# A change to a kernel

A Trainium2 kernel in raw Bass. Each change is traced through the code before it is run; then its result is given, and at the end why.

## The inputs

From the reference program:

~~~python
D_MODEL = 2048
BATCH = 1
SEQ = 512
DEPTH = 1
DEC_BATCH = 1
DEC_SEQ = 32
PAST_LEN = 512
CHUNK = 64
RMS_EPS = 1e-6
GDN_HEADS = 8
GDN_HEAD_DIM = 128
GDN_WIDTH = GDN_HEADS * GDN_HEAD_DIM
GDN_CONV = 4
GDN_CONV_DIM = 3 * GDN_WIDTH
DIFF_HEADS = 8
DIFF_HEAD_DIM = 64
DIFF_V_DIM = 2 * DIFF_HEAD_DIM
DIFF_QK_WIDTH = DIFF_HEADS * 2 * DIFF_HEAD_DIM
DIFF_WIDTH = DIFF_HEADS * DIFF_V_DIM
ATTN_BLOCK = 128
MEM_TOKENS = 256
MEM_HEADS = 4
MEM_HEAD_DIM = D_MODEL // MEM_HEADS
PEER_HEADS = 8
PEER_N_KEYS = 128
PEER_EXPERTS = PEER_N_KEYS * PEER_N_KEYS
PEER_TOPK = 16
PEER_QUERY_DIM = 256
PEER_HALF = PEER_QUERY_DIM // 2
PEER_BLOCK = 128
IN_SIZES = (GDN_CONV_DIM, GDN_WIDTH, GDN_HEADS, GDN_HEADS, DIFF_QK_WIDTH, DIFF_QK_WIDTH, DIFF_WIDTH, D_MODEL, D_MODEL)
IN_COLS = sum(IN_SIZES)
kernel_name = 'hybrid_stream_gdn_diffattn_peer_step'
~~~

The reference program's inputs, by name, type and shape:

~~~text
x_prompt: float32 [1, 512, 2048]
x_sample: float32 [1, 32, 2048]
cache_diff_k: float32 [1, 1, 512, 8, 128]
cache_diff_v: float32 [1, 1, 512, 8, 128]
state_gdn: float32 [1, 1, 8, 128, 128]
state_conv: float32 [1, 1, 3, 3072]
cache_mem_k: float32 [1, 1, 256, 4, 512]
cache_mem_v: float32 [1, 1, 256, 4, 512]
mem_prompt: float32 [1, 256, 2048]
norm_mix_g: float32 [1, 2048]
w_in: float32 [1, 2048, 11280]
gdn_conv_w: float32 [1, 4, 3072]
gdn_a_log: float32 [1, 8]
gdn_dt_bias: float32 [1, 8]
gdn_norm_g: float32 [1, 128]
diff_lambda_q1: float32 [1, 64]
diff_lambda_k1: float32 [1, 64]
diff_lambda_q2: float32 [1, 64]
diff_lambda_k2: float32 [1, 64]
diff_subln_g: float32 [1, 128]
w_branch_a: float32 [1, 1024, 2048]
w_branch_b: float32 [1, 1024, 2048]
w_out: float32 [1, 2048, 2048]
norm_cross_g: float32 [1, 2048]
norm_mem_g: float32 [1, 2048]
w_mq: float32 [1, 2048, 2048]
w_mk: float32 [1, 2048, 2048]
w_mv: float32 [1, 2048, 2048]
w_mo: float32 [1, 2048, 2048]
norm_ffn_g: float32 [1, 2048]
peer_w_q: float32 [1, 2048, 2048]
peer_sub_keys: float32 [1, 8, 2, 128, 128]
peer_u: float32 [1, 16384, 2048]
peer_v: float32 [1, 16384, 2048]
final_norm_g: float32 [2048]
~~~

## The kernel

This version passes the check below. Parts that the changes do not touch are left out, as marked.

~~~python
from contextlib import ExitStack
import numpy as np
import concourse.bass as bass
from concourse import mybir
F32 = mybir.dt.float32
F32R = mybir.dt.float32r
U32 = mybir.dt.uint32
ACT = mybir.ActivationFunctionType
ALU = mybir.AluOpType
AX = mybir.AxisListType
P = 128
D = 2048
KD = D // P
NP_, NS = 512, 32
NT = NP_ + NS
HN = NT // 2
MEM = 256
HEADS = 8
DH = 128
CH = 64
NCH = NP_ // CH
NPAD = NP_ + CH
LEVELS = 6
MH, MD = 4, 512
EPS = 1e-6
NKEY = 128
TOPK = 16
QT = 5
R = 4
TAIL = 128
ND = NT - TAIL
Q_AT = (0, 128, 256, ND, 384)
Q_TAIL = 3
GT = 32
NGT = ND // GT
QUAD = 4
LAM_INIT = 0.2
T_MV, T_MK, T_GDN, T_FILL = 0, 16, 32, 64
T_MERGE, T_OUT, T_MQ, T_MO, T_PQ = 120, 136, 152, 168, 184
N_STREAM = T_PQ
N_FILL, F_GATE = T_MERGE - T_FILL, 24
F_TILE, F_HALF, F_SLOTS = 2 * KD, KD, 4
GDN_FILL = {"c_qb": 8, "c_kv": 16, "d_gu": 4, "d_a": 26, "d_r": (8, 7, 7, 7, 7), "a_x": 4, "d_rr": 9,
            "a_vn": 5, "a_o": 4}
ATT_FILL = {"vt": 4, "a": (8, 11, 13, 16, 15), "aT": 2, "obs": 3}
GDN_UNITS, ATT_UNITS = 128, 80
# ... lines 47 to 50 left out
N_WEIGHTS = T_PQ + 16
E_ROWS, E_V, E_END = 32, 16 + 128, 16 + 128 + 128
N_BLOCKS = NKEY // 8
ROW_B, ROW_C = 16, 24
ROW_D = ROW_C + 4 * NGT
CONST = {}
# ... lines 57 to 61 left out
N_CONST = _n
SMALL = {}
# ... lines 64 to 69 left out
N_SMALL = _n
def program(nc, t):
    with ExitStack() as ctx:
        def sem(name):
            return ctx.enter_context(nc.semaphore(name))
        base = -(-nc.sbuf_base // 32) * 32
        ring = ctx.enter_context(nc.sbuf_tensor("ring", [P, R, D], F32))
        H = ctx.enter_context(nc.sbuf_tensor("H", [P, KD, NT], F32))
        BIG = 2 * KD * NT
        OAB_N = HEADS * NPAD + HEADS * NT
        arena = ctx.enter_context(nc.sbuf_tensor("arena", [P, BIG + OAB_N], F32))
        TMP_N = 7680
        tmp = ctx.enter_context(nc.sbuf_tensor("tmp", [P, TMP_N], F32))
        const = ctx.enter_context(nc.sbuf_tensor("const", [P, N_CONST], F32))
        small = ctx.enter_context(nc.sbuf_tensor("small", [P, N_SMALL], F32))
        lamb = ctx.enter_context(nc.sbuf_tensor("lamb", [P, 8], F32))
        psum = ctx.enter_context(nc.psum_tensor("psum", [P, 8, 512], F32))
        def view(buf, start, *shape):
            n = int(np.prod(shape))
            v = buf[:, start:start + n]
            if len(shape) == 2:
                v = v.rearrange("p (a b) -> p a b", a=shape[0])
            if len(shape) == 3:
                v = v.rearrange("p (a b c) -> p a b c", a=shape[0], b=shape[1])
            return v, start + n
        def cst(name, rows=P):
            o, w = CONST[name]
            return const[0:rows, o:o + w]
        def sml(name):
            o, w = SMALL[name]
            return small[:, o:o + w]
# ... lines 101 to 105 left out
        X, _ = view(arena, 0, KD, NT)
        M, _ = view(arena, KD * NT, KD, NT)
        QKV, qkv_end = view(arena, 0, 3 * HEADS, NPAD)
        OA, _ = view(arena, BIG, HEADS, NPAD)
        OB, _ = view(arena, BIG + HEADS * NPAD, HEADS, NT)
        OC, _ = view(arena, BIG, KD, NT)
# ... lines 112 to 126 left out
        NORMS = ["mem", "mix", "cross", "ffn", "final"]
        def norm_halves(name):
            return [(0, MEM)] if name == "mem" else [(0, HN), (HN, HN)]
        def norm_act(act, name, src, dst):
            m = NORMS.index(name)
            for c in range(4):
                nc.scalar.activation(dst[:, 4 * c:4 * c + 4, :], src[:, 4 * c:4 * c + 4, :],
                                     ACT.Square).then_inc(sq_ready, 1)
            act.wait_ge(ss_ready, m + 1)
            halves = norm_halves(name)
            nc.scalar.activation(root[:, 0:len(halves), 0:halves[0][1]],
                                 psum[:, 4:4 + len(halves), 0:halves[0][1]],
                                 ACT.Sqrt, bias=eps, scale=1.0 / D).then_inc(root_ready, 1)
        def norm_pe(pe, name, dst):
            m = NORMS.index(name)
            for c in range(4):
                pe.wait_ge(sq_ready, 4 * m + c + 1)
                for k in range(4 * c, 4 * c + 4):
                    for b, (o, w) in enumerate(norm_halves(name)):
                        mm = nc.tensor.matmul(psum[:, 4 + b, 0:w], ones, dst[:, k, o:o + w],
                                              start=(k == 0), stop=(k == KD - 1))
            mm.then_inc(ss_ready, 1)
        def norm_dve(dve, name, src, dst, gain, quarter=None):
            m = NORMS.index(name)
            dve.wait_ge(root_ready, m + 1)
# ... lines 152 to 164 left out
        def freed(tile):
            return tile - (N_FILL if tile >= T_MERGE else 0) - 2 - T_MK + 1
# ... lines 167 to 179 left out
        def done(off, i=None, per=None):
            off -= N_FILL if off >= T_MERGE else 0
            return off + 1 if i is None else i * per + (off + 1)
# ... lines 183 to 190 left out
        BG = arena[0:64, a_end:a_end + NPAD]
# ... lines 192 to 228 left out
        def hc(ap, w=CH):
            return ap.rearrange("p (h c) -> p h c", c=w)
        def bW(rows):
            return psum[0:rows, 6:8, :].rearrange("p b (h c) -> p (b h) c", c=DH)
# ... lines 233 to 272 left out
        def hregion(start, a, b):
            return view(H[:, :, :].rearrange("p a b -> p (a b)"), start, a, b)
# ... lines 275 to 289 left out
        AT_RING, AT_H, AT_X = 0, R * D, R * D + KD * NT
        AT_M = AT_X + KD * NT
        AT_OAB = AT_M + KD * NT
        AT_TMP = AT_OAB + OAB_N
        def placed(name, offset, shape, dt=F32R):
            v = nc.alloc_sbuf_tensor_at(name, [P] + list(shape), dt, offset=base + 4 * offset)
            return v[tuple(slice(None) for _ in range(1 + len(shape)))]
        def as_f32(ap):
            return ap.bitcast(F32)
        e_raw = [ring[:, b, :] for b in range(R)]
        e_lo = [placed(f"e_lo{b}", AT_RING + b * D, [D]) for b in range(R)]
        e_hi = [placed(f"e_hi{b}", AT_X + b * D, [D]) for b in range(2)]
# ... lines 302 to 316 left out
        last, e = view(arena, e, 1, NKEY)
        last = last[:, 0, :]
# ... lines 319 to 329 left out
        tiu = ctx.enter_context(nc.sbuf_tensor("tiu", [P, QT, 2 * TOPK], U32))
        selu = ctx.enter_context(nc.sbuf_tensor("selu", [P, 3, QT, TOPK], U32))
        eidx = ctx.enter_context(nc.sbuf_tensor("eidx", [P, P], U32))
        pk = {n: sem("peer_" + n) for n in
              "keys_in qs s sev top gexp sl slT slTe eq g gev gfree hTp hTe idx".split()}
        x_saved, x_back = sem("x_saved"), sem("x_back")
        hid, e = view(tmp, 0, 2, ND)
        slotT, e = view(tmp, e, 3, 4 * P)
        OH = []
# ... lines 339 to 344 left out
        CQ = QUAD * ND
        c_hi = [placed(f"c_hi{b}", AT_TMP + 2 * ND + 2 * b * CQ, [QUAD, ND]) for b in range(2)]
        c_lo = [placed(f"c_lo{b}", AT_TMP + 2 * ND + (2 * b + 1) * CQ, [QUAD, ND]) for b in range(2)]
        assert 2 * ND + 4 * CQ <= TMP_N
        hidv = [view(arena, BIG + 2 * b * CQ, QUAD, ND)[0] for b in range(2)]
        gatv = [view(arena, BIG + (2 * b + 1) * CQ, NGT, QUAD * GT)[0] for b in range(2)]
        assert 4 * CQ <= OAB_N
        pick_v = [view(arena, KD * NT + b * D, 1, D)[0][:, 0, :] for b in range(4)]
        Y = H[:, :, :]
        Z = M
        e_in = [sem(f"e_in{b}") for b in range(R)]
        e_rounded, e_split, e_end = sem("e_rounded"), sem("e_split"), sem("e_end")
        h_made, h_rounded, h_split = sem("h_made"), sem("h_rounded"), sem("h_split")
        q_free, hid_free, hid_ready = sem("q_free"), sem("hid_free"), sem("hid_ready")
# ... lines 359 to 361 left out
        hidv_in, gatv_in = [sem(f"hidv_in{b}") for b in range(2)], [sem(f"gatv_in{b}") for b in range(2)]
        c_ready, c_rounded, c_split = sem("c_ready"), sem("c_rounded"), sem("c_split")
        y_full, y_free, y_out = sem("y_full"), sem("y_free"), sem("y_out")
        def upto(count, reg=None, per=0):
            return count if reg is None else reg * per + count
        def tail_slots(r):
            if r < ROW_C:
                return range(0)
            if r < ROW_D:
                return range((r - ROW_C) * 3 // 2, (r - ROW_C + 1) * 3 // 2)
            done = 6 * NGT
            return range(min(TAIL, done + (r - ROW_D) * 6 // 5), min(TAIL, done + (r - ROW_D + 1) * 6 // 5))
        def tail_two(r):
            return [*tail_slots(r), *tail_slots(r + 1)]
        ROW_DOTS = max(r for r in range(NKEY) if len(tail_slots(r)))
        block = ctx.enter_context(nc.Block())
        @block.sync
        def _(sp):
# ... lines 380 to 386 left out
            def next_tile(i, k):
                return t["weights"][bass.ds(i * R + k, 1)].rearrange("o p n -> p (o n)")
            with sp.Fori(1, T_FILL // R + 1) as i:
                for k in range(R):
                    sp.wait_ge(tile_done, i * R + (k - R + 1))
                    sp.dma_start(ring[:, k, :], next_tile(i, k)).then_inc(w_full[k], 16)
            for tile in range(T_FILL + R, T_MERGE + R):
                sp.wait_ge(fill_full, 2 * (tile - R - T_FILL + 1))
                sp.dma_start(ring[:, tile % R, :], t["weights"][tile]).then_inc(w_full[tile % R], 16)
            with sp.Fori(T_MERGE // R + 1, N_STREAM // R) as i:
                for k in range(R):
                    sp.wait_ge(tile_done, i * R + (k - R + 1 - N_FILL))
                    sp.dma_start(ring[:, k, :], next_tile(i, k)).then_inc(w_full[k], 16)
            def load(n, src, reg=None, per=0):
                if reg is None and n < R:
                    sp.wait_ge(tile_done, N_STREAM - N_FILL - R + n + 1)
                else:
                    sp.wait_ge(e_end, upto(n - R + 1, reg, per))
                sp.dma_start(e_raw[n % R], src).then_inc(e_in[n % R], 16)
            def queries_and_rows(reg=None):
                for j in range(2):
                    query = t["weights"][T_PQ + j] if reg is None else \
                        t["weights"][bass.ds(reg * 2 + (T_PQ + j), 1)].rearrange("o p n -> p (o n)")
                    row = t["uT"][j] if reg is None else \
                        t["uT"][bass.ds(reg * 2 + j, 1)].rearrange("o p n -> p (o n)")
                    load(2 * j, query, reg, 4)
                    load(2 * j + 1, row, reg, 4)
            queries_and_rows()
            with sp.Fori(1, ROW_B // 2) as i:
                queries_and_rows(i)
            for r in range(ROW_B, NKEY - 8):
                load(r + 16, t["uT"][r])
            for b in range(2):
                sp.wait_ge(g_out[b], 16 * ((NGT + 1 - b) // 2))
            def load_quad(k):
                b = k % 2
                sp.wait_ge(hid_out[1], 16 * (QUAD // 2) * (k + 1))
                sp.wait_ge(hid_out[0], 16 * (QUAD // 2) * (k + 1))
                if k >= 2:
                    sp.wait_ge(c_split, k - 1)
                sp.dma_start(hidv[b], t["hid"][QUAD * k:QUAD * k + QUAD].rearrange("r p n -> p r n"))\
                    .then_inc(hidv_in[b], 16)
                sp.dma_start(gatv[b], t["gates"][:, :, QUAD * k:QUAD * k + QUAD, :].rearrange("t p r n -> p t (r n)"))\
                    .then_inc(gatv_in[b], 16)
            for k in range(2):
                load_quad(k)
            for r in range(NKEY - 8, NKEY):
                load(r + 16, t["uT"][r])
            for B in range(N_BLOCKS):
                for half in range(2):
                    for p in range(4):
                        m = 4 * B + p
                        cols = slice(half * D // 2, (half + 1) * D // 2)
                        n = E_V + 8 * B + 4 * half + p
                        sp.wait_ge(e_end, n - R + 1)
                        sp.dma_start(e_raw[n % R].rearrange("p (r n) -> p r n", r=2),
                                     t["v"][2 * m:2 * m + 2, :, cols].rearrange("r p n -> p r n"))\
                            .then_inc(e_in[n % R], 16)
                    if B < N_BLOCKS - 1:
                        load_quad(2 * B + 2 + half)
            sp.wait_ge(norm_ready, len(NORMS))
            sp.dma_start(t["y"], Z).then_inc(y_out, 16)
            sp.wait_ge(y_out, 16)
        @block.gpsimd
        def _(pool):
            nc.gpsimd.memset(xp[:, :, 0:3], 0.0).then_inc(zeroed, 1)
            for g in range(4):
                pool.wait_ge(staged, g + 1)
                pool.dma_start(t["mem_v"][:, :, g * 512:(g + 1) * 512], stage[g % 2]).then_inc(stage_out[g % 2], 16)
            for k in range(KD):
                pool.wait_ge(staged, 4 + k + 1)
                pool.dma_start(t["mem_k"][k], stage[k % 2][:, 0, 0:MEM]).then_inc(stage_out[k % 2], 16)
            pool.wait_ge(norm_ready, 2)
            nc.gpsimd.memset(QKV[:, :, NT:NPAD], 0.0)
            nc.gpsimd.memset(OA[:, :, NT:NPAD], 0.0)
            nc.gpsimd.memset(BG, 0.0)
            pool.drain().then_inc(zeroed, 1)
            pool.wait_ge(ba_done, 1)
            nc.gpsimd.memset(Sp, 0.0).then_inc(zeroed, 1)
            pool.wait_ge(conv_done, 3 * HEADS)
            pool.wait_ge(qk_done, HEADS)
            pool.dma_start(t["conv_state"], conv_out).then_inc(outs, 16)
            pool.wait_ge(s["d_s"], NCH)
            pool.dma_start(t["state_p"], Sp).then_inc(outs, 16)
            pool.wait_ge(outs, 32)
            pool.dma_start(Sp, t["state_in"]).then_inc(state_in, 16)
            pool.wait_ge(s["d_s"], NCH + 1)
            pool.dma_start(t["state_s"], Sp).then_inc(outs, 16)
            def rows_of(h):
                for j, src in enumerate((t["q_rows"], t["k_rows"], t["v_rows"])):
                    pool.dma_start(rows[h % 2][:, j, :], src[h]).then_inc(rows_in[h % 2], 16)
            def cache_of(h):
                pool.dma_start(kc, t["cache_k"][h]).then_inc(at["cache_in"], 16)
                pool.dma_start(vc, t["cache_v"][h]).then_inc(at["cache_in"], 16)
# ... lines 481 to 497 left out
            pool.dma_start(X, t["xT"]).then_inc(x_again, 16)
            with pool.Fori(0, KD // 2) as i:
                for b in range(2):
                    src = t["gate_in"][:, bass.ds(i * 2 + b, 1)].rearrange("g o p n -> p (g o) n")
                    pool.wait_ge(merged, i * 2 + (b + 1))
                    pool.dma_start(gate2[b], src).then_inc(gate_in[b], 16)
            for b in range(2):
                pool.wait_ge(stage_out[b], 16 * 10)
            with pool.Fori(0, MH) as h:
                srcs = [t["mem_k"][bass.ds(h * 4, 4)].rearrange("c p n -> p c n"),
                        t["cmem_k"][bass.ds(h * 4, 4)].rearrange("c p n -> p c n"),
                        t["mem_v"][:, :, bass.ds(h * MD, MD)],
                        t["cmem_v"][:, :, bass.ds(h * MD, MD)]]
                pool.wait_ge(ca["qfree"], h + 1)
                for dst, src in zip((mkp, mks, mvp, mvs), srcs):
                    pool.dma_start(dst, src).then_inc(ca_kv, 16)
            pool.wait_ge(x_done, 2)
            pool.dma_start(t["x_mid"], X).then_inc(x_saved, 16)
# ... lines 516 to 518 left out
            def save_hid(r, reg=None, per=0):
                dst = t["hid"][r] if reg is None else \
                    t["hid"][bass.ds(reg * per + r, 1)].rearrange("o p n -> p (o n)")
                pool.wait_ge(hid_ready, upto(r + 1, reg, per))
                pool.dma_start(dst, hid[:, r % 2, :]).then_inc(hid_out[r % 2], 16)
            with pool.Fori(0, ROW_C // 2) as i:
                for q in range(2):
                    save_hid(q, i, 2)
            pool.wait_ge(pk["idx"], 1)
            def take_u(k):
                if k >= 2:
                    pool.wait_ge(dotted, k - 1)
                pool.indirect_dma_start(pick_u[k % 2], None, t["u"], bass.IndirectOffsetOnAxis(eidx[:, k:k + 1], 0))\
                    .then_inc(u_picked[k % 2], 16)
            for r in range(ROW_C, NKEY):
                for k in tail_slots(r + 1) if r > ROW_C else tail_two(r):
                    take_u(k)
                save_hid(r)
                if r < ROW_D and r % 4 == 3:
                    g = (r - ROW_C) // 4
                    pool.wait_ge(pk["gev"], g + 1)
                    pool.dma_start(t["gates"][g], Gs[g % 2]).then_inc(g_out[g % 2], 16)
            pool.wait_ge(e_end, E_V)
            pool.dma_start(Y, t["x_mid"]).then_inc(x_back, 16)
            experts = t["v"].rearrange("r p n -> (r p) n")
            for k in range(TAIL):
# ... lines 545 to 549 left out
        def _(pe):
            pe.wait_ge(consts_in, 32)
            def wait_first(semaphore, value):
                pe.wait_ge(semaphore, value)
                pe.sem_inc(pe_turn, 1)
# ... lines 555 to 597 left out
            def fill(u, units):
                for u in range(u, u + units):
# ... lines 600 to 603 left out
                    if k == 0 and half >= 2:
                        pe.wait_ge(fill_free, half - 1)
                    b = half % 2
                    mm = nc.tensor.matmul(psum[:, b, 0:HN], ring[:, tile % R, k * P:(k + 1) * P],
# ... lines 608 to 611 left out
            def gdn_block(c, u):
# ... lines 613 to 680 left out
                pe.wait_ge(s["a_o"], one)
                nc.tensor.matmul(bG, ones, sqo, start=True, stop=True).then_inc(s["p_oss"], 1)
                return u
            pe.wait_ge(qk_done, HEADS)
# ... lines 685 to 807 left out
            pe.wait_ge(ca["oev"], 2 + 16)
            with pe.Fori(0, 4) as i:
                for k in range(4):
                    gemm_tile(pe, (i, 4, T_MO + k), OC)
            norm_pe(pe, "ffn", H)
            for k in range(KD):
                if k % 4 == 0:
                    pe.wait_ge(h_made, k // 4 + 1)
                mm = nc.tensor.transpose(psum[:, 4 + k // 4, (k % 4) * P:(k % 4 + 1) * P], H[:, k, ND:NT], ident)
                if k % 4 == 3:
                    mm.then_inc(pk["hTp"], 1)
            def split_products(n, c):
                w_hi, w_lo = e_hi[n % 2][:, c * P:(c + 1) * P], e_lo[n % R][:, c * P:(c + 1) * P]
                return (w_hi, h_hi), (w_hi, h_lo), (w_lo, h_hi)
            def query_tile(n, j, reg):
                pe.wait_ge(e_split, upto(n + 1, reg, 4))
                pe.wait_ge(q_free, upto(j + 1, reg, 2))
                for c in range(KD):
                    if reg is None and j == 0 and c % 4 == 0:
                        pe.wait_ge(h_split, c // 4 + 1)
                    for i, (w, h) in enumerate(split_products(n, c)):
                        for b in range(2):
                            mm = nc.tensor.matmul(psum[:, b, 0:HN], w, h[:, c, b * HN:(b + 1) * HN],
                                                  start=(c == 0 and i == 0), stop=(c == KD - 1 and i == 2))
                mm.then_inc(e_end, 1)
            def row_tile(n, r, reg=None, per=0, rows=0):
                pe.wait_ge(e_split, upto(n + 1, reg, per))
                pe.wait_ge(hid_free, upto(r + 1, reg, rows))
                for c in range(KD):
                    for i, (w, h) in enumerate(split_products(n, c)):
                        mm = nc.tensor.matmul(psum[:, 2 + r % 2, 0:ND], w, h[:, c, 0:ND],
                                              start=(c == 0 and i == 0), stop=(c == KD - 1 and i == 2))
                mm.then_inc(e_end, 1)
            def scores(j, reg):
                key = skT[:, j, :] if reg is None else skT[:, bass.ds(reg * 2 + j, 1), :].rearrange("p o n -> p (o n)")
                pe.wait_ge(pk["qs"], upto(j + 1, reg, 2))
                pe.wait_ge(pk["sev"], upto(j + 1, reg, 2))
                for q in range(QT):
                    rows = P if q < 4 else NS
                    out = psum[0:rows, 4 + 2 * j + q // 4, (q % 4) * P:(q % 4 + 1) * P]
                    mm = nc.tensor.matmul(out, qps[:, j, Q_AT[q]:Q_AT[q] + rows], key, start=True, stop=True)
                mm.then_inc(pk["s"], 1)
            def queries_and_rows(reg=None):
                for j in range(2):
                    query_tile(2 * j, j, reg)
                    row_tile(2 * j + 1, j, reg, 4, 2)
                    if reg is None and j == 0:
                        pe.wait_ge(pk["keys_in"], 16)
                        pe.wait_ge(pk["hTe"], 4)
                    scores(j, reg)
            queries_and_rows()
            with pe.Fori(1, ROW_B // 2) as i:
                queries_and_rows(i)
            for r in range(ROW_B, ROW_C):
                row_tile(r + 16, r)
                if r == ROW_C - 3:
                    pe.wait_ge(pk["sl"], 1)
                    for j in range(3):
                        for b, q in enumerate((0, 1, 2, 4)):
                            mm = nc.tensor.transpose(psum[:, 4 + j, b * P:(b + 1) * P], slots[:, j, q, :], ident)
                    mm.then_inc(pk["slT"], 1)
            def gate_step(step, reg=None):
                pe.wait_ge(pk["eq"], upto(step + 1, reg, 16))
                pe.wait_ge(pk["gfree"], upto(step + 1, reg, 16))
                for n in range(4):
                    mm = nc.tensor.matmul(psum[:, 4 + step % 4, n * P:(n + 1) * P], OH[step % 2][:, 1, n],
                                          OH[step % 2][:, 0, n], start=True, stop=True)
                mm.then_inc(pk["g"], 1)
            with pe.Fori(0, NGT // 2) as i:
                for q in range(8):
                    row_tile(ROW_C + q + 16, ROW_C + q, i, 8, 8)
                    for g in range(2):
                        gate_step(2 * q + g, i)
            for r in range(ROW_D - 4, ROW_D):
                row_tile(r + 16, r)
                for g in range(2):
                    gate_step(2 * (r - ROW_C) + g)
            with pe.Fori(0, (NKEY - ROW_D) // 4) as i:
                for q in range(4):
                    row_tile(ROW_D + q + 16, ROW_D + q, i, 4, 4)
            pe.wait_ge(pk["gfree"], 8 * NGT + 4)
            pe.wait_ge(hid_free, NKEY + 2)
            pe.sem_inc(y_free, 8)
            def pair_tile(half, p, reg):
                n = E_V + 4 * half + p
                quad = p // 2
                pe.wait_ge(e_split, upto(n + 1, reg, 8))
                if half == 0 and p % 2 == 0:
                    pe.wait_ge(c_split, upto(quad + 1, reg, 2))
                for d in range(8):
                    if p == 0:
                        pe.wait_ge(y_free, upto(8 * half + d + 1, reg, 16))
                    for r in range(2):
                        cols = slice((r * 8 + d) * P, (r * 8 + d + 1) * P)
                        w_hi, w_lo = e_hi[n % 2][:, cols], e_lo[n % R][:, cols]
                        for j, (w, c) in enumerate(((w_hi, c_hi), (w_hi, c_lo), (w_lo, c_hi))):
                            mm = nc.tensor.matmul(psum[:, d, 0:ND], w, c[quad][:, 2 * (p % 2) + r, :],
                                                  start=(p == 0 and r == 0 and j == 0),
                                                  stop=(p == 3 and r == 1 and j == 2))
                    if p == 3:
                        mm.then_inc(y_full, 1)
                if p == 3:
                    pe.drain().then_inc(e_end, 1)
                else:
                    mm.then_inc(e_end, 1)
            with pe.Fori(0, N_BLOCKS) as i:
                for half in range(2):
                    for p in range(4):
                        pair_tile(half, p, i)
            pe.wait_ge(tail_sum, TAIL)
            pe.wait_ge(y_free, 16 * N_BLOCKS + 4)
            for k in range(KD):
                mm = nc.tensor.transpose(psum[:, k // 4, (k % 4) * P:(k % 4 + 1) * P], ytok[:, k * P:(k + 1) * P],
                                         ident)
                if k % 4 == 3:
                    mm.then_inc(tail_T, 1)
            pe.wait_ge(y_free, 16 * N_BLOCKS + 8)
            norm_pe(pe, "final", Z)
        @block.scalar
        def _(act):
            act.wait_ge(consts_in, 32)
            act.wait_ge(mem_in, 16)
            norm_act(act, "mem", memT, hmT)
            for g in range(4):
                act.wait_ge(tile_done, T_MV + 4 * g + 4)
                if g >= 2:
                    act.wait_ge(stage_out[g % 2], 16)
                nc.scalar.activation(stage[g % 2], psum[:, 2 * (g % 2):2 * (g % 2) + 2, :], ACT.Copy)\
                    .then_inc(mv_free, 1)
                act.drain().then_inc(staged, 1)
            for n in range(KD):
                act.wait_ge(tile_done, T_MK + n + 1)
                act.wait_ge(stage_out[n % 2], 16 * (2 + n // 2))
                nc.scalar.activation(stage[n % 2][:, 0, 0:MEM], psum[:, 2 * (n % 2), 0:MEM], ACT.Copy)\
                    .then_inc(acc_free, 1)
                act.drain().then_inc(staged, 1)
            act.wait_ge(x_in, 16)
            norm_act(act, "mix", X, H)
            act.wait_ge(lam_parts, 1)
            nc.scalar.activation(lamb[:, 2:4], lamb[:, 0:2], ACT.Exp).then_inc(lam_exp, 1)
            act.wait_ge(ba_full, 1)
            act.wait_ge(zeroed, 2)
            ba = psum[:, 6:8, 0:HN]
            def halves(ap):
                return ap.rearrange("p (h n) -> p h n", n=HN)
            bgw = BG[:, 0:NT]
            dt, al = sml("dt_bias")[32:40, :], sml("a_log")[32:40, :]
            nc.scalar.activation(halves(bgw[0:8, :]), ba[0:8], ACT.Sigmoid)
            nc.scalar.activation(halves(bgt[32:40, 0:NT]), ba[32:40], ACT.Abs, bias=dt)
            nc.scalar.activation(halves(bgw[32:40, :]), ba[32:40], ACT.Relu, bias=dt).then_inc(ba_free, 1)
            act.drain()
            nc.scalar.activation(bgt[32:40, 0:NT], bgt[32:40, 0:NT], ACT.Exp, scale=-1.0)
            nc.scalar.activation(lamb[32:40, 6:7], al, ACT.Exp)
            act.drain()
            nc.scalar.activation(bgt[32:40, 0:NT], bgt[32:40, 0:NT], ACT.Ln, bias=1.0).then_inc(ba_parts, 1)
            state = sml("conv_state").rearrange("p (c n) -> p c n", n=3)
            act.wait_ge(zeroed, 1)
            with act.Fori(0, HEADS) as i:
                for j in range(3):
                    tail = state[:, bass.ds(i * 3 + j, 1), :].rearrange("p o n -> p (o n)")
# ... lines 968 to 976 left out
                    if j < 2:
# ... lines 978 to 980 left out
                        nc.scalar.activation(sqk[:, j, :], cq[:, j, :], ACT.Square).then_inc(qk_sq, 1)
                    else:
                        v = QKV[:, bass.ds(i + 2 * HEADS, 1), :].rearrange("p o n -> p (o n)")
                        nc.scalar.activation(v[:, 0:NP_], yc[:, j, 0:NP_], ACT.Silu)
# ... lines 985 to 992 left out
            def serve(u, units):
                for half in range(u // F_HALF, (u + units) // F_HALF):
                    n, b, slot = half // 2, half % 2, half % F_SLOTS
                    cols = slice(b * HN, (b + 1) * HN)
                    if n < F_GATE:
                        dst = t[("q_rows", "k_rows", "v_rows")[n % 3]][n // 3][:, cols]
                    else:
                        dst = t["gate_in"][(n - F_GATE) // KD, (n - F_GATE) % KD][:, cols]
                    act.wait_ge(fill_full, half + 1)
                    if half >= F_SLOTS:
                        act.wait_ge(fill_out[slot], 16 * (half // F_SLOTS))
                    nc.scalar.activation(fst[:, slot, :], psum[:, b, 0:HN], ACT.Copy,
                                         scale=0.125 if n < F_GATE and n % 3 == 0 else 1.0).then_inc(fill_free, 1)
                    act.wait_ge(fill_free, half + 1)
                    act.dma_start(dst, fst[:, slot, :]).then_inc(fill_out[slot], 16)
                return u + units
            def gdn_block(c, dyn, u):
# ... lines 1010 to 1089 left out
            with act.Fori(0, 4) as i:
                for k in range(4):
                    dst = M[:, bass.ds(i * 4 + k, 1), :].rearrange("p o (h n) -> p (o h) n", n=HN)
                    act.wait_ge(tile_done, done(T_MQ + k, i, 4))
                    nc.scalar.activation(dst, acc[k % 2], ACT.Copy, scale=MD ** -0.5).then_inc(acc_free, 1)
            act.drain()
            act.sem_inc(ca["oev"], 2)
# ... lines 1097 to 1123 left out
            def round_e(n, reg=None, per=0):
                act.wait_ge(e_in[n % R], upto(16 * (n // R + 1), reg, 16 * per // R))
                if reg is not None or n >= 2:
                    act.wait_ge(e_end, upto(n - 1, reg, per))
                nc.scalar.activation(e_hi[n % 2], e_raw[n % R], ACT.Copy).then_inc(e_rounded, 1)
            def query_out(n, j, reg=None):
                act.wait_ge(e_end, upto(n + 1, reg, 4))
                nc.scalar.activation(halves(qps[:, j, :]), psum[:, 0:2, 0:HN], ACT.Copy).then_inc(q_free, 1)
                act.drain().then_inc(pk["qs"], 1)
            def row_out(n, r, reg=None, per=0, rows=0):
                act.wait_ge(e_end, upto(n + 1, reg, per))
                if reg is not None or r >= 2:
                    act.wait_ge(hid_out[r % 2], upto(16 * (r // 2), reg, 8 * rows))
                nc.scalar.activation(hid[:, r % 2, :], psum[:, 2 + r % 2, 0:ND], ACT.Gelu_apprx_tanh)\
                    .then_inc(hid_free, 1)
                act.drain().then_inc(hid_ready, 1)
# ... lines 1140 to 1148 left out
            def queries_and_rows(reg=None):
                for j in range(2):
                    query_out(2 * j, j, reg)
                    round_e(2 * j + 2, reg, 4)
                    row_out(2 * j + 1, j, reg, 4, 2)
                    round_e(2 * j + 3, reg, 4)
# ... lines 1155 to 1169 left out
            def gate_out(step):
                g, k = step // 8, step % 8
                dst = Gs[g % 2][:, :, 4 * k:4 * k + 4].rearrange("p a n -> p n a")
                act.wait_ge(pk["g"], step + 1)
                if k == 0 and g >= 2:
                    act.wait_ge(g_out[g % 2], 16 * (g // 2))
                nc.scalar.activation(dst, psum[:, 4 + step % 4, :].rearrange("p (n a) -> p n a", n=4),
                                     ACT.Copy).then_inc(pk["gfree"], 1)
                if k == 7:
                    act.drain().then_inc(pk["gev"], 1)
            def round_c(k):
                act.wait_ge(c_ready, k + 1)
                if k >= 2:
                    act.wait_ge(e_end, E_V + 8 * (k // 2 - 1) + 4 + 2 * (k % 2) + 2)
                nc.scalar.activation(c_hi[k % 2], hidv[k % 2], ACT.Copy).then_inc(c_rounded, 1)
            for r in range(ROW_C, NKEY):
                row_out(r + 16, r)
# ... lines 1187 to 1207 left out
        def _(dve):
# ... lines 1209 to 1256 left out
            def over_heads(mask):
                return mask.unsqueeze(1).to_broadcast([CH, HEADS, CH])
# ... lines 1259 to 1368 left out
            with dve.Fori(0, 4) as i:
                for d in range(4):
# ... lines 1371 to 1379 left out
                    dve.drain().then_inc(merged, 1)
            def residual(first):
                with dve.Fori(0, 4) as i:
                    for k in range(4):
                        dst = X[:, bass.ds(i * 4 + k, 1), :].rearrange("p o (h n) -> p (o h) n", n=HN)
                        dve.wait_ge(tile_done, done(first + k, i, 4))
                        nc.vector.tensor_tensor(dst, dst, acc[k % 2], ALU.add).then_inc(acc_free, 1)
                dve.drain().then_inc(x_done, 1)
            dve.wait_ge(x_again, 16)
            residual(T_OUT)
            norm_dve(dve, "cross", X, H, sml("g_cross"))
            with dve.Fori(0, MH) as h:
                dve.wait_ge(ca["s"], h * 2 + 1)
                nc.vector.tensor_reduce(mst[:, 0:4], psum[:, 4:6, :].rearrange("p b (q n) -> p (b q) n", n=MEM),
                                        AX.X, ALU.max, negate=True).then_inc(ca["m"], 1)
                dve.wait_ge(ca["s"], h * 2 + 2)
                nc.vector.tensor_reduce(mst[0:NS, 4:5], psum[0:NS, 6, 0:MEM], AX.X, ALU.max, negate=True)\
# ... lines 1397 to 1409 left out
            NEG = -3.0e38
# ... lines 1411 to 1416 left out
            def split_e(n, reg=None, per=0):
                dve.wait_ge(e_rounded, upto(n + 1, reg, per))
                nc.vector.tensor_tensor(e_lo[n % R], e_raw[n % R], as_f32(e_hi[n % 2]), ALU.subtract)\
                    .then_inc(e_split, 1)
            split_e(0)
            nc.vector.memset(tv[:, 4, :], 0.0)
# ... lines 1423 to 1427 left out
            def tiles(buf, lo, hi):
                return [buf[0:P if q < 4 else NS, q, lo:hi] for q in range(QT)]
# ... lines 1430 to 1454 left out
            def candidates(i):
# ... lines 1456 to 1469 left out
                dve.drain()
            def best_of(cols):
                for q in range(QT):
                    nc.vector.max(bestv[:, q, 8:16], cwork[:, q, :])
# ... lines 1474 to 1483 left out
                dve.drain()
            def keys_of(a, cols):
                four = [P, QT, TOPK, TOPK]
                eq4 = eqb.rearrange("p (q k) j -> p q k j", q=QT)
                nc.vector.tensor_tensor(eq4, abf[:, a].unsqueeze(3).to_broadcast(four),
                                        iota[:, 0:TOPK].unsqueeze(1).unsqueeze(1).to_broadcast(four),
                                        ALU.is_equal)
                dve.drain()
                nc.vector.tensor_tensor(eq4, eq4, tif4[:, :, a, :].unsqueeze(2).to_broadcast(four), ALU.mult)
                dve.drain()
                nc.vector.tensor_reduce(slots[:, a, :, cols], eq4, AX.X, ALU.add)
                dve.drain()
            top_keys(0, 0)
            split_e(3)
            split_e(4)
            with dve.Fori(0, HEADS - 1) as i:
                cols = bass.ds(i * TOPK, TOPK)
                top_keys(i, 1)
                split_e(5, i, 4)
                candidates(i)
                split_e(6, i, 4)
                best_of(cols)
                top_keys(i, 2)
                split_e(7, i, 4)
                keys_of(0, cols)
                split_e(8, i, 4)
                keys_of(1, cols)
            cols = slice((HEADS - 1) * TOPK, HEADS * TOPK)
            top_keys(HEADS - 1, 1)
            split_e(33)
            candidates(HEADS - 1)
            split_e(34)
            best_of(cols)
            split_e(35)
            for a in range(2):
                keys_of(a, cols)
            dve.sem_inc(pk["top"], 1)
            split_e(36)
# ... lines 1522 to 1540 left out
            def one_hots(step):
                oh = OH[step % 2]
                if step >= 2:
                    dve.wait_ge(pk["g"], step - 1)
                for n in range(4):
                    tok = 4 * step + n
                    nc.vector.tensor_scalar(oh[:, 0, n], iota, slotT[:, 0, tok:tok + 1], slotT[:, 2, tok:tok + 1],
                                            ALU.is_equal, ALU.mult)
                    nc.vector.tensor_scalar(oh[:, 1, n], iota, slotT[:, 1, tok:tok + 1], None, ALU.is_equal)
                dve.drain().then_inc(pk["eq"], 1)
            def tail_dot(k):
                dve.wait_ge(u_picked[k % 2], 16 * (k // 2 + 1))
                nc.vector.scalar_tensor_tensor(out=pick_u[k % 2], in0=pick_u[k % 2], scalar=1.0, in1=Htok,
                                               op0=ALU.mult, op1=ALU.mult, accum_out=hid_t[:, k:k + 1])\
                    .then_inc(dotted, 1)
            def coefficients(k):
                b = k % 2
                for sem_in in (hidv_in, gatv_in):
                    dve.wait_ge(sem_in[b], 16 * (k // 2 + 1))
                c = hidv[b].rearrange("p r (t n) -> p t r n", t=NGT)
                nc.vector.tensor_tensor(c, c, gatv[b].rearrange("p t (r n) -> p t r n", r=QUAD), ALU.mult)\
                    .then_inc(c_ready, 1)
            def split_c(k):
                dve.wait_ge(c_rounded, k + 1)
                nc.vector.tensor_tensor(c_lo[k % 2], hidv[k % 2], as_f32(c_hi[k % 2]), ALU.subtract)\
                    .then_inc(c_split, 1)
            for r in range(ROW_C, NKEY):
                if r < ROW_D:
                    for g in range(2):
                        one_hots(2 * (r - ROW_C) + g)
                split_e(r + 17)
                if r >= NKEY - 3 and r < NKEY - 1:
                    split_c(r - (NKEY - 3))
                for k in tail_slots(r):
                    tail_dot(k)
                if r == ROW_DOTS:
                    dve.wait_ge(hid_act, 1)
                    nc.vector.tensor_tensor(coef_t, hid_t, gate_t, ALU.mult)
                    dve.drain()
                    for k in range(2):
                        coefficients(k)
            def tail_add(k):
                dve.wait_ge(v_picked[k % 4], 16 * (k // 4 + 1))
                if k == 0:
                    add = nc.vector.tensor_scalar(ytok, pick_v[0], coef_t[:, 0:1], None, ALU.mult)
                else:
                    add = nc.vector.scalar_tensor_tensor(out=ytok, in0=pick_v[k % 4], scalar=coef_t[:, k:k + 1],
                                                         in1=ytok, op0=ALU.mult, op1=ALU.add)
                dve.drain().then_inc(tail_sum, 1)
            def sums(B, half):
                for d in range(8):
                    dst = Y[:, 8 * half + d, 0:ND]
                    dve.wait_ge(y_full, 16 * B + 8 * half + d + 1)
                    nc.vector.tensor_tensor(dst, dst, psum[:, d, 0:ND], ALU.add).then_inc(y_free, 1)
            for B in range(N_BLOCKS):
                more = B < N_BLOCKS - 1
                for half in range(2):
                    for p in range(4):
                        m = 8 * B + 4 * half + p
                        if E_V + m + 1 < E_END:
                            split_e(E_V + m + 1)
                        if B and m % 8 == 0:
                            split_c(2 * B + 1)
                        if more and m % 8 == 7:
                            split_c(2 * B + 2)
                        if p == 3:
                            if m == 3:
                                dve.wait_ge(x_back, 16)
                            sums(B, half)
                        tail_add(m)
                        if more and (m % 8 == 3 or m % 8 == 4):
                            coefficients(2 * B + 2 + (m % 8) // 4)
            for c in range(4):
                dst = Y[:, 4 * c:4 * c + 4, ND:NT]
                dve.wait_ge(tail_T, c + 1)
                nc.vector.tensor_tensor(dst, dst, psum[:, c, :].rearrange("p (k n) -> p k n", k=4), ALU.add)
            dve.drain().then_inc(x_done, 1)
            norm_dve(dve, "final", Y, Z, sml("g_final"))
INPUTS = [("consts", (P, N_CONST)), ("small", (P, N_SMALL)), ("xT", (P, KD, NT)), ("memT", (P, KD, MEM)),
          ("w_ba", (P, KD, 64)), ("weights", (N_WEIGHTS, P, D)), ("uT", (NKEY, P, D)), ("u", (NKEY * P, D)),
          ("v", (NKEY, P, D)),
          ("sub_keys", (P, 2 * HEADS, NKEY)), ("state_in", (P, HEADS, DH)), ("ndist", (P, 4, NP_)),
          ("ndist_s", (NS, NT)), ("cache_k", (HEADS, P, NP_)), ("cache_v", (HEADS, P, 4, DH)),
          ("cmem_k", (KD, P, MEM)), ("cmem_v", (P, 2, D))]
OUTPUTS = [("y", (P, KD, NT)), ("k_rows", (HEADS, P, NT)), ("v_rows", (HEADS, P, NT)),
           ("mem_k", (KD, P, MEM)), ("mem_v", (P, 2, D)), ("state_p", (P, HEADS, DH)),
           ("state_s", (P, HEADS, DH)), ("conv_state", (P, HEADS, 18))]
def constants():
    c = np.zeros((P, N_CONST), np.float32)
    def put(name, a):
        o, w = CONST[name]
        a = np.asarray(a, np.float32)
        c[:a.shape[0], o:o + w] = a
    i, j = np.arange(CH)[:, None], np.arange(CH)[None, :]
    put("ident", np.eye(P))
    put("ones", np.ones((P, P)))
    put("upper", i <= j)
    put("ge", i <= j)
    put("strict", i > j)
    put("nstrict", -1.0 * (i > j))
    put("levels", np.concatenate([(i // (2 << l) == j // (2 << l)) & (i // (1 << l) % 2 == 1)
                                  & (j // (1 << l) % 2 == 0) for l in range(LEVELS)], 1))
    put("iota", np.tile(np.arange(P), (P, 1)))
    put("eps", np.full((P, 2), EPS))
    put("slopes", np.tile(2.0 ** (-8.0 * (np.arange(HEADS) + 1) / HEADS), (P, 1)))
    q, k = np.arange(NP_)[:, None], np.arange(NP_)[None, :]
    dist = np.where(k // CH <= q // CH, -np.abs(q - k), -1e30).astype(np.float32)
    qs, ks = NP_ + np.arange(NS)[:, None], np.arange(NT)[None, :]
    dist_s = np.where(ks // CH <= qs // CH, -np.abs(qs - ks), -1e30).astype(np.float32)
    return c, np.ascontiguousarray(dist.reshape(4, P, NP_).transpose(1, 0, 2)), dist_s
def tiles(w):
    K, N = w.shape
    return w.reshape(K // P, P, N // P, P).transpose(2, 1, 0, 3).reshape(N // P, P, -1)
def chunked(w):
    return w.T.reshape(w.shape[1] // P, P, w.shape[0]).transpose(1, 0, 2)
def lay_out(i):
# ... lines 1657 to 1666 left out
    stream[T_GDN + 3:T_FILL:4] = z_t
    for j, w in enumerate((dq_t, dk_t, dv_t)):
        stream[T_FILL + j:T_FILL + F_GATE:3] = w
    stream[T_FILL + F_GATE:T_FILL + F_GATE + KD] = ga_t
# ... lines 1671 to 1678 left out
    small = np.zeros((P, N_SMALL), np.float32)
    def put(name, v, rows=slice(0, P)):
        o, w = SMALL[name]
        small[rows, o:o + w] = v
# ... lines 1683 to 1687 left out
    put("g_diff", i["diff_subln_g"][0][:, None])
    put("dt_bias", i["gdn_dt_bias"][0][:, None], slice(32, 40))
    put("a_log", i["gdn_a_log"][0][:, None], slice(32, 40))
    put("lambdas", np.concatenate([i["diff_lambda_" + n][0] for n in ("q1", "k1", "q2", "k2")])[None, :])
    put("conv_w", i["gdn_conv_w"][0].reshape(4, 3, HEADS, P).transpose(3, 2, 1, 0).reshape(P, -1))
# ... lines 1693 to 1706 left out
def kernel(**inputs):
# ... lines 1708 to 1713 left out
    for name, shape in INPUTS:
# ... lines 1715 to 1717 left out
        t[name] = nc.dram_tensor("in_" + name, a.shape, F32, kind="ExternalInput").ap()
    for name, shape in OUTPUTS:
        t[name] = nc.dram_tensor("out_" + name, shape, F32, kind="ExternalOutput").ap()
    for name, shape in (("gates", (NGT, P, NKEY, GT)), ("hid", (NKEY, P, ND)), ("x_mid", (P, KD, NT)),
                        ("q_rows", (HEADS, P, NT)), ("gate_in", (2, KD, P, NT))):
        t[name] = nc.dram_tensor(name, shape, F32, kind="Internal").ap()
# ... lines 1724 to 1737 left out
~~~

## The check

Each version is built for the chip and then run in the instruction-level simulator with its race detector on. The run must end, and the outputs must be finite and agree with the reference within bounds. A version can fail by a data race, a semaphore race, a deadlock, NaN or inf, wrong values, a read of memory that it has not written, or a refusal by the build. The simulator fills memory that was never written with NaN and refuses most reads of bytes that still belong to an earlier tile.

## Change 1, to the kernel above

~~~diff
--- before.py
+++ after.py
@@ -436,7 +436,8 @@
                 for half in range(2):
                     for p in range(4):
                         m = 4 * B + p
-                        cols = slice(half * D // 2, (half + 1) * D // 2)
+                        side = half if B % 2 == 0 else 1 - half
+                        cols = slice(side * D // 2, (side + 1) * D // 2)
                         n = E_V + 8 * B + 4 * half + p
                         sp.wait_ge(e_end, n - R + 1)
                         sp.dma_start(e_raw[n % R].rearrange("p (r n) -> p r n", r=2),
@@ -888,40 +889,46 @@
             pe.wait_ge(pk["gfree"], 8 * NGT + 4)
             pe.wait_ge(hid_free, NKEY + 2)
             pe.sem_inc(y_free, 8)
-            def pair_tile(half, p, reg):
-                n = E_V + 4 * half + p
-                quad = p // 2
-                pe.wait_ge(e_split, upto(n + 1, reg, 8))
-                if half == 0 and p % 2 == 0:
-                    pe.wait_ge(c_split, upto(quad + 1, reg, 2))
-                for d in range(8):
-                    if p == 0:
-                        pe.wait_ge(y_free, upto(8 * half + d + 1, reg, 16))
-                    for r in range(2):
-                        cols = slice((r * 8 + d) * P, (r * 8 + d + 1) * P)
-                        w_hi, w_lo = e_hi[n % 2][:, cols], e_lo[n % R][:, cols]
-                        for j, (w, c) in enumerate(((w_hi, c_hi), (w_hi, c_lo), (w_lo, c_hi))):
-                            mm = nc.tensor.matmul(psum[:, d, 0:ND], w, c[quad][:, 2 * (p % 2) + r, :],
-                                                  start=(p == 0 and r == 0 and j == 0),
-                                                  stop=(p == 3 and r == 1 and j == 2))
-                    if p == 3:
-                        mm.then_inc(y_full, 1)
-                if p == 3:
-                    pe.drain().then_inc(e_end, 1)
-                else:
-                    mm.then_inc(e_end, 1)
-            with pe.Fori(0, N_BLOCKS) as i:
-                for half in range(2):
-                    for p in range(4):
-                        pair_tile(half, p, i)
+            def pair_tiles(m0, begins, ends, seg, reg=None):
+                for p in range(4):
+                    n = E_V + m0 + p
+                    first, last = begins and p == 0, ends and p == 3
+                    pe.wait_ge(e_split, upto(n + 1, reg, 16))
+                    if m0 % 8 == 0 and p % 2 == 0:
+                        pe.wait_ge(c_split, upto(m0 // 4 + p // 2 + 1, reg, 4))
+                    for d in range(8):
+                        if first:
+                            pe.wait_ge(y_free, upto(8 * seg + d + 1, reg, 16))
+                        for r in range(2):
+                            cols = slice((r * 8 + d) * P, (r * 8 + d + 1) * P)
+                            w_hi, w_lo = e_hi[n % 2][:, cols], e_lo[n % R][:, cols]
+                            for j, (w, c) in enumerate(((w_hi, c_hi), (w_hi, c_lo), (w_lo, c_hi))):
+                                mm = nc.tensor.matmul(psum[:, d, 0:ND], w, c[p // 2][:, 2 * (p % 2) + r, :],
+                                                      start=(first and r == 0 and j == 0),
+                                                      stop=(last and r == 1 and j == 2))
+                        if last:
+                            mm.then_inc(y_full, 1)
+                    if last:
+                        pe.drain().then_inc(e_end, 1)
+                    else:
+                        mm.then_inc(e_end, 1)
+            pair_tiles(0, True, True, 0)
+            with pe.Fori(0, N_BLOCKS // 2 - 1) as i:
+                pair_tiles(4, True, False, 1, i)
+                pair_tiles(8, False, True, 1, i)
+                pair_tiles(12, True, False, 2, i)
+                pair_tiles(16, False, True, 2, i)
+            pair_tiles(8 * N_BLOCKS - 12, True, False, N_BLOCKS - 1)
+            pair_tiles(8 * N_BLOCKS - 8, False, True, N_BLOCKS - 1)
+            pair_tiles(8 * N_BLOCKS - 4, True, True, N_BLOCKS)
             pe.wait_ge(tail_sum, TAIL)
-            pe.wait_ge(y_free, 16 * N_BLOCKS + 4)
+            pe.wait_ge(y_free, 8 * N_BLOCKS + 12)
             for k in range(KD):
                 mm = nc.tensor.transpose(psum[:, k // 4, (k % 4) * P:(k % 4 + 1) * P], ytok[:, k * P:(k + 1) * P],
                                          ident)
                 if k % 4 == 3:
                     mm.then_inc(tail_T, 1)
-            pe.wait_ge(y_free, 16 * N_BLOCKS + 8)
+            pe.wait_ge(y_free, 8 * N_BLOCKS + 16)
             norm_pe(pe, "final", Z)
         @block.scalar
         def _(act):
@@ -1587,10 +1594,10 @@
                     add = nc.vector.scalar_tensor_tensor(out=ytok, in0=pick_v[k % 4], scalar=coef_t[:, k:k + 1],
                                                          in1=ytok, op0=ALU.mult, op1=ALU.add)
                 dve.drain().then_inc(tail_sum, 1)
-            def sums(B, half):
+            def sums(seg):
                 for d in range(8):
-                    dst = Y[:, 8 * half + d, 0:ND]
-                    dve.wait_ge(y_full, 16 * B + 8 * half + d + 1)
+                    dst = Y[:, 8 * (seg % 2) + d, 0:ND]
+                    dve.wait_ge(y_full, 8 * seg + d + 1)
                     nc.vector.tensor_tensor(dst, dst, psum[:, d, 0:ND], ALU.add).then_inc(y_free, 1)
             for B in range(N_BLOCKS):
                 more = B < N_BLOCKS - 1
@@ -1603,10 +1610,10 @@
                             split_c(2 * B + 1)
                         if more and m % 8 == 7:
                             split_c(2 * B + 2)
-                        if p == 3:
-                            if m == 3:
-                                dve.wait_ge(x_back, 16)
-                            sums(B, half)
+                        if m == 3:
+                            dve.wait_ge(x_back, 16)
+                        if m % 8 == 3 or m == 8 * N_BLOCKS - 1:
+                            sums((m + 1) // 8)
                         tail_add(m)
                         if more and (m % 8 == 3 or m % 8 == 4):
                             coefficients(2 * B + 2 + (m % 8) // 4)
~~~

### Trace

1. The diff, in order.
- SP: `side` swaps the column halves of `t["v"]` for odd B. Touches `e_raw` slots and DRAM columns.
- PE: `pair_tile` becomes `pair_tiles(m0, begins, ends, seg, reg)`. PSUM groups on banks 0..7 may span eight tiles. Touches waits on `e_split`, `c_split`, `y_free` and increments of `y_full`, `e_end`.
- PE: the calls become one peeled call, a loop of `N_BLOCKS // 2 - 1` trips, and three peeled calls.
- PE: final `y_free` waits become `8 * N_BLOCKS + 12` and `+ 16`.
- DVE: `sums(seg)` picks the Y half by `seg % 2` and waits `y_full` at `8 * seg + d + 1`.
- DVE: `sums` runs only at `m % 8 == 3` and at the last m; the `x_back` wait stands alone at m == 3.

2. SP order. N_BLOCKS = 128 // 8 = 16. For B = 0 the sides are 0, 1; for B = 1 they are 1, 0; for B = 2 they are 0, 1; for B = 15 they are 1, 0. Tiles by side: 0..3 side 0, 4..11 side 1, 12..19 side 0, and so on, 116..123 side 1, 124..127 side 0. `side * D // 2` gives 0 or 1024, so shape and bounds of the transfer are unchanged. Rows stay `2m, 2m+1` with m = 4B + p, so a tile still pairs with block B's coefficients.

3. PE coverage. The first call takes tiles 0..3, seg 0. Trip i = 0 takes 4..7 and 8..11 as seg 1, 12..15 and 16..19 as seg 2. Trip 3 adds 48: tiles 52..67, segs 7 and 8. Trip 6 adds 96: tiles 100..115, segs 13 and 14. The peeled calls start at 116, 120 and 124, with segs 15, 15, 16. All 128 tiles appear once. Segment s holds side s % 2: seg 15 side 1, seg 16 side 0, matching step 2. Here the loop stride of 16 tiles keeps `n % 2` and `n % R` fixed, and E_V = 144 is a multiple of 4, so buffer slots agree with SP's.

4. Does a start flag wipe half a sum? In `pair_tiles(8, False, True, 1, i)`, `first` is false throughout, so no start is set. In `pair_tiles(4, True, False, 1, i)` start is set once per bank at p == 0, r == 0, j == 0. Each bank d holds one group of 416 fp32 columns, 1664 bytes of 2048. The Trainium skill's PSUM page says a starting matmul clears written-bits for the whole bank on the touched quadrants and later ones accumulate where bits are set. No second group opens in a bank before the first ends, so the eight-tile sum is intact.

5. `e_split` and `c_split`. Tile n waits for n + 1, plus 16 per trip: tile 4 waits 149, tile 100 waits 149 + 96 = 245 = 144 + 101. `c_split` is waited at blocks' first halves, `m0 % 8 == 0`. m0 = 8 gives 3 and 4, block 1's quads 2 and 3; m0 = 16 gives 5 and 6; trip 6 adds 24, so m0 = 8 gives 27 and 28, block 13's quads 26 and 27. m0 = 120 gives 31 and 32. m0 = 4 and 12 are second halves whose quads were already waited for. The index `c[p // 2]` is the former `c[quad]`.

6. Can `c_hi` be rewritten under a reader? `round_c(2)` waits `e_end` at E_V + 6, tile 5 finished, the last reader of quad 0. `round_c(3)` waits E_V + 8, tile 7 finished. These counts are per tile and the tile count is unchanged. `split_c` follows via `c_rounded`, which protects `c_lo`.

7. `e_end` at tiles where p == 3 but the segment does not end. The increment sits on the last matmul instead of a drain. Is the slot released early? The Trainium skill's TensorE page says matmuls start and finish in program order, and an increment on the engine instruction fires on completion. All reads of `e_hi` and `e_lo` for that tile are in matmuls up to that one. Segment-ending tiles put `y_full` on the last matmul and use the drain for `e_end`, so each tile adds exactly one.

8. `y_free`. It begins at 8 through `pe.sem_inc(y_free, 8)`. Segment s, bank d needs segment s - 1's read: 8 + 8(s - 1) + d + 1 = 8s + d + 1, the coded value. Seg 0 needs 1..8, satisfied. Seg 1 + 2i uses `upto(8 + d + 1, i, 16)`: i = 6 gives 104 + d + 1 = 8 * 13 + d + 1. Seg 16 needs 129..136. Every bank is rewritten only after DVE has read it; matmuls at p > 0 follow that wait on the same engine. While a last tile fills bank d + 1, DVE touches at most d, so no bank is shared.

9. `y_full`. Seventeen segments add 8 each, 136. DVE at m = 3 calls `sums(0)` and waits 1..8; m = 11 calls `sums(1)`, 9..16; m = 123 calls `sums(15)`, 121..128; m = 127 calls `sums(16)`, 129..136. Each wait demands the increment of its own bank. Y destinations are 8 * (seg % 2) + d, the side held by the segment.

10. Final waits. Total `y_free` is 8 + 136 = 144 = 8 * 16 + 16. The value 140 means banks 0..3 of seg 16 have been read, and the transposes write banks 0..3. At 144 all banks are free before `norm_pe` uses 4 and 5. Both also follow `tail_sum` at 128, still incremented once per m.

11. Deadlock between DVE and PE. At m = 3 DVE has issued `split_e` through tile 4, and segment 0 needs tiles 0..3 and splits 1, 2, done at r = 125 and 126. At m = 7 it splits tile 8, then `split_c(2)` needs `e_end` for tile 5; tile 5 lies past tile 4's `y_free`, supplied at m = 3. At m = 8 `split_e` of tile 9 and then `split_c(3)` need tile 7 finished, whose split came at m = 6. At m = 11 segment 1 needs tiles through 11, split at m = 10, and quads 2 and 3. At m = 123 and 127 the same holds. ScalarE's order in this phase is left out, but the shown helpers depend on `e_end` and `c_ready`, whose order is kept.

12. SP in the cycle. For B = 1 half 0, `load_quad(4)` waits `c_split` 3, made at m = 7; half 1 waits 4, made at m = 8. Neither lies behind a `sums` needing later tiles: `sums(1)` needs tiles up to 11, and their loads come before that half-1 `load_quad` or directly behind c_split 3. Tile 12's load, needed by the split before `sums(1)`, waits for `e_end` of tile 8, reachable once tile 8 has quads 2 and its split. No cycle closes.

13. Same-engine hazards on DVE. `x_back` is waited before the first `sums`. Two visits to one Y half are two segments apart, with `tail_add` drains between. After `sums(16)`, `tail_add(127)` drains before the ND:NT additions, and another drain precedes `x_done`. The removed `sums` at m % 8 == 7 protected only the banks, and step 8's counts replace that.

14. Result. New operands are the same slices on the same engines. Riskiest is the bank group held open across tiles 4..11 while DVE reads the preceding segment; it closes by `pe.wait_ge(y_free, upto(8 * seg + d + 1, reg, 16))`. No printed count disagrees. The remaining doubt lies in ScalarE's unseen ordering and the pool's v-gather lines. The forecast is a pass.

Verdict before the run: it passes the check (chance of passing: 93 in 100).

### Result

The version passed the check. It also gave the right result on a Trainium2 chip.

## Why change 1 passed

A near version deadlocked:

~~~text
DeadlockException: Deadlock detected!
simulate(): machine quiescent with 27 timeline(s) still parked — deadlock:
  core 0 I-11088: parked on SemWait { wait: SyncWait { sync_type: semaphore, id: 254, ant_name: Some("y_free"), wait_mode: sem_ge_reg, wait_value: None, wait_reg: Some("PE_tmp_11085") }, receive_overhead_ns: 29 }
  core 0 I-15351: parked on SemWait { wait: SyncWait { sync_type: semaphore, id: 225, ant_name: Some("e_end"), wait_mode: sem_ge_imm, wait_value: Some(149), wait_reg: None }, receive_overhead_ns: 8 }
[cut]
~~~

From that version to this one:

~~~diff
--- before.py
+++ after.py
@@ -896,5 +896,5 @@
                     pe.wait_ge(e_split, upto(n + 1, reg, 16))
                     if m0 % 8 == 0 and p % 2 == 0:
-                        pe.wait_ge(c_split, upto((m0 + 2 * p) // 4 + 1, reg, 4))
+                        pe.wait_ge(c_split, upto(m0 // 4 + p // 2 + 1, reg, 4))
                     for d in range(8):
                         if first:
@@ -1614,5 +1614,5 @@
                             dve.wait_ge(x_back, 16)
                         if m % 8 == 3 or m == 8 * N_BLOCKS - 1:
-                            sums((m + 5) // 8)
+                            sums((m + 1) // 8)
                         tail_add(m)
                         if more and (m % 8 == 3 or m % 8 == 4):
~~~

The weak spot is the segment number that `sums` gets when a sum spans two blocks. `sums((m + 1) // 8)` maps m = 3, 11, 123 and 127 to segments 0, 1, 15 and 16. Each wait, `8 * seg + d + 1`, then asks for a bank that PE can finish without a later read.

The near version used `(m + 5) // 8`. At m = 3 that is segment 1, so DVE waits for `y_full` 9, while segment 0 supplies only 8. PE at tile 4 waits for `y_free` 9 and holds the initial 8. Neither can move. The message fits: a `y_free` wait on a PE register is parked, and so is `e_end` 149, which tile 4 would supply (tile 3 brings it to 148). The DVE wait is likely in the cut part. The other differing line is inert: for `m0 % 8 == 0` and p = 0 or 2, both forms give `m0 // 4 + p // 2 + 1`.

The rule comes from the code: a wait must not need an increment that lies behind the waiter's own next one. The values stay right because `side` follows the segment's parity, and only `first` sets start. The PSUM page says matmuls without it accumulate where the bits are set.

The trace in hindsight. The forecast was right. Step 9 decided it, by tying each `sums` call to its segment, with steps 8 and 11 closing the cycle between PE and DVE. Step 12 is false in "or directly behind c_split 3": tiles 8..11 are all queued before `load_quad(4)`, the one that waits `c_split` 3; the first load behind it is tile 12. Its conclusion stands. The doubts in steps 11 and 14 about the left-out ScalarE order and v-gather lines rested on unseen code. The passing check settles them for the simulator; the chip run gave the right result, but one run does not prove every schedule.

To carry over. When an accumulation is regrouped so that its evacuation comes at fewer loop positions, compute the segment index at the first, a middle and the last call, and compare the full and free counts on both engines.
